# Two-layer block: gated short convolution, differential attention, squared-ReLU MLPs

A Trainium2 kernel in raw Bass, and a series of changes to it. Each change is traced through the code, then its result is given.

SP streams weight slabs into the two slots of `w_raw`; ScalarE copies each into a ring of four `w_hi` slots, VectorE subtracts to form `w_lo`, and TensorE issues three matmuls per chunk from the two halves. After the convolution layer, the first MLP and the attention, the last MLP runs over `NQ = 4` quarters of eight up units each. Its down projection is formed as seven products per quarter, whose operands are blocks, or sums and differences of blocks: `s_sum` builds the latter for the activations, `t_sum` for the weights in `b_raw`. VectorE adds every product from PSUM into `x_tok`, and SP stores the finished parts. Counting semaphores order everything: `s_whi` and `s_wlo` for weight halves, `s_xhi` and `s_xlo` for activation halves, `s_dp` for products and `s_dv` for additions.

## The inputs

The reference program's inputs, by name, type and shape:

~~~text
x: float32 [1, 512, 1024]
a_norm: float32 [1, 1024]
a_w_in: float32 [1, 1024, 3072]
a_conv: float32 [1, 3, 1024]
a_w_out: float32 [1, 1024, 1024]
kv_norm: float32 [1024]
w_kv: float32 [1024, 2048]
k_norm: float32 [64]
b_norm: float32 [1, 1024]
w_q: float32 [1, 1024, 1024]
q_norm: float32 [1, 64]
lam_q1: float32 [1, 64]
lam_k1: float32 [1, 64]
lam_q2: float32 [1, 64]
lam_k2: float32 [1, 64]
sub_norm: float32 [1, 128]
w_o: float32 [1, 1024, 1024]
mlp_norm: float32 [2, 1024]
w_up: float32 [2, 1024, 4096]
w_down: float32 [2, 4096, 1024]
~~~

## The kernel

This version passes the check below. Parts that the changes do not touch are left out, as marked.

~~~python
import math
from contextlib import ExitStack
import concourse.bass as bass
from concourse import mybir
F32 = mybir.dt.float32
F32R = mybir.dt.float32r
BF16 = mybir.dt.bfloat16
ALU = mybir.AluOpType
ACT = mybir.ActivationFunctionType
AX_X = mybir.AxisListType.X
P = 128
T = 512
TB = T // P
D = 1024
KC = D // P
NQ = 4
H = 8
HD = 64
EPS = 1e-6
NEG = -1e30
LAM_INIT = 0.8 - 0.6 * math.exp(-0.3 * 1)
SLAB = 1024
N_PAR = 12
RAW = 2
RING = 4
AHEAD = 2
ACC = 4
BC, STAT = 6, 7
B_AT, B_O, B_T, B_Q = 4, 5, 6, 7
KV_BANKS = 6
Q_BANK = (4, 5, 0, 1, B_Q, B_Q, B_Q, B_Q)
QT_BANK = (B_T, B_O, B_T, B_O, B_T, B_T, B_T, B_T)
STEPS = 4 * H
WO_FILL = {(3, 1): (0,), (3, 2): (1,), (4, 1): (2,), (5, 1): (3,), (6, 1): (4,), (7, 1): (5,)}
WO_EARLY = {(2, 3): 0, (3, 3): 1, (4, 2): 2, (5, 2): 3}
K_T_AFTER = 7
X_BANK = (4, 5, 6, 7, 2, 3, 4, 5)
WO_BANK = (B_Q, 1, 2, 3, 0, 1, 2, 3)
WO_SPLITS = ((4, 5), (), (6,), (7,), (), (), (8,), (), (9,))
N_IN, N_OUT = 24, 8
S_IN = 0
S_OUT = S_IN + N_IN
S_MLP0 = S_OUT + N_OUT
S_KV = S_MLP0 + NQ * 16
S_Q = S_KV + 16
S_WO = S_Q + H
S_MLP1 = S_WO + 8
S_END = S_MLP1 + NQ * 16
# ... lines 49 to 51 left out
def slot(n):
    return n % RING
def freed(n):
    return n - RING + 1 if n >= RING else 0
PRODUCTS = 7
PER_Q = 8 + 2 * PRODUCTS
RA, RB, RC = (4, 5), (6, 7), (2, 3)
CHAIN = (RA, RC, RB, RA, RB, RA, RA)
FRESH = (True, True, True, False, False, False, False)
C_PART = ((0, 0), (0, 0), (1, 1), (0, 1), (0, 1), (1, 1), (1, 0))
ADDED = (0, 5, 1, 2, 3, 4, 6)
def added(q, p, tb):
    return 14 * q + 2 * ADDED[p] + tb + 1
def entry(q, e):
    return S_MLP1 + PER_Q * q + e
def at_start(i):
    return isinstance(i, int) and i == 0
def build(nc, x, a_norm, a_w_in, a_conv, a_w_out, kv_norm, w_kv, k_norm, b_norm, w_q, q_norm,
          lam_q1, lam_k1, lam_q2, lam_k2, sub_norm, w_o, mlp_norm, w_up, w_down, out):
    with ExitStack() as ctx:
        def sb(name, shape, dt=F32):
            return ctx.enter_context(nc.sbuf_tensor(name, shape, dt))
        def sem(name):
            return ctx.enter_context(nc.semaphore(name))
# ... lines 76 to 78 left out
        with nc.sbuf_tensor("ah", [P, 16, T], F32R) as ah:
# ... lines 80 to 115 left out
        ps = ctx.enter_context(nc.psum_tensor("ps", [P, 8, T], F32))
# ... lines 117 to 149 left out
        s_whi = sem("s_whi")
        s_wlo = sem("s_wlo")
        s_used = sem("s_used")
        s_acc = sem("s_acc")
# ... lines 154 to 187 left out
        s_qlo = sem("s_qlo")
        s_S = sem("s_S")
        s_mx = sem("s_mx")
        s_exp = sem("s_exp")
# ... lines 192 to 207 left out
        s_xhi = sem("s_xhi")
        s_xlo = sem("s_xlo")
        s_dp = sem("s_dp")
        s_dv = sem("s_dv")
        s_fT = sem("s_fT")
        s_fc = sem("s_fc")
# ... lines 214 to 225 left out
        def _(sp):
            def load(n, src, off=0):
                if n >= RAW:
                    sp.wait_ge(s_wlo, off + n - RAW + 1)
                dst = w_raw[:, n % RAW, :].rearrange("p (k c) -> p k c", k=src.shape[1])
                sp.dma_start(dst, src).then_inc(s_raw[n % RAW], 16)
            def small(dst, src):
                sp.dma_start(dst, src).then_inc(s_par, 16)
            def cols(w, c):
                return w[:, :, c * P:(c + 1) * P]
            def load_x(c2):
                two = slice(c2 * 2 * P, (c2 + 1) * 2 * P)
                sp.dma_start(x_tok[:, :, two], x_d[:, :, two]).then_inc(s_x[c2], 16)
            load_x(0)
            sp.dma_start(w_raw[:, 0, 0:4 * P].rearrange("p (k c) -> p k c", k=4),
                         win_d[:, 0:4, KC * P:(KC + 1) * P]).then_inc(s_w0, 16)
            load_x(1)
            sp.dma_start(w_raw[:, 0, 4 * P:8 * P].rearrange("p (k c) -> p k c", k=4),
                         win_d[:, 4:8, KC * P:(KC + 1) * P]).then_inc(s_raw[0], 16)
            load_x(2)
            load_x(3)
            for j in range(KC):
                for i, part in enumerate((1, 2, 0)):
                    if j or i:
                        load(S_IN + 3 * j + i, cols(win_d, part * KC + j))
                    if j == 0 and i == 2:
                        with nc.allow_non_contiguous_dma(reason="conv taps: one float a feature"):
                            sp.dma_start(conv[:, :, :], a_conv.rearrange("l w (k p) -> p (l w) k", p=P)).then_inc(s_conv, 16)
                if j == 2:
                    with nc.allow_non_contiguous_dma(reason="gains: one float a feature"):
# ... lines 256 to 269 left out
            def mlp(layer, base):
                with sp.Fori(0, NQ) as q:
                    for j in range(8):
                        load(base + j, up_d[layer][:, :, bass.ds(q * D + j * P, P)], q * 16)
                    for m in range(8):
                        load(base + 8 + m, dn_d[layer][:, bass.ds(q * KC, KC), m * P:(m + 1) * P], q * 16)
# ... lines 276 to 282 left out
            def load_up(q, j):
                n = S_MLP1 + 8 * q + j
                if j >= 2:
                    sp.wait_ge(s_wlo, entry(q, j - 1))
                else:
                    sp.wait_ge(s_wlo, entry(q - 1, 7 + j) if q else n - 1)
                sp.dma_start(w_raw[:, n % RAW, :].rearrange("p (k c) -> p k c", k=KC),
                             up_d[1][:, :, q * D + j * P:q * D + (j + 1) * P]).then_inc(s_raw[n % RAW], 16)
            def load_down(q, part):
                if q:
                    sp.wait_ge(s_wlo, entry(q - 1, (22, 12, 20, 18)[part]))
                k0, n0 = q * KC + 4 * (part % 2), T * (part // 2)
                for i in range(2):
                    sp.dma_start(b_raw[:, 2 * part + i, :].rearrange("p (k c) -> p k c", k=2),
                                 dn_d[1][:, k0 + 2 * i:k0 + 2 * i + 2, n0:n0 + T]).then_inc(s_b[part], 16)
            for m in range(KC):
                if m == 6:
                    sp.wait_ge(s_S, STEPS)
                    for part in (0, 2, 3, 1):
                        load_down(0, part)
                load(S_WO + m, cols(wo_d, m))
            for q in range(NQ):
                load_up(q, 0)
                load_up(q, 1)
                if q:
                    for part in (1, 3, 2, 0):
                        load_down(q, part)
                for j in range(2, 8):
                    load_up(q, j)
            for p in (4, 5, 1, 6):
                half, nh = C_PART[p]
                for tb in range(2):
                    t = 2 * half + tb
                    sp.wait_ge(s_dv, added(NQ - 1, p, tb))
                    sp.dma_start(out_d[:, t, nh * T:(nh + 1) * T], x_tok[:, t, nh * T:(nh + 1) * T]).then_inc(s_out, 16)
            sp.wait_ge(s_out, 16 * KC)
        @block.gpsimd
        def _(pool):
            nc.gpsimd.memset(ident[:], 0.0).then_inc(s_zero, 1)
            nc.gpsimd.memset(maskb[:], 0.0).then_inc(s_zero, 1)
            pool.wait_ge(s_zero, 2)
            nc.gpsimd.affine_select(out=ident[:], in_=ident[:], compare_op=ALU.not_equal, fill=1.0, base=0,
                                    pattern=[[-1, P]], channel_multiplier=1).then_inc(s_zero, 1)
            nc.gpsimd.affine_select(out=maskb[:], in_=maskb[:], compare_op=ALU.is_ge, fill=NEG, base=0,
                                    pattern=[[-1, P]], channel_multiplier=1).then_inc(s_zero, 1)
            nc.gpsimd.memset(mhalf[:], -0.5).then_inc(s_zero, 1)
            def norm(i):
                if i > NORM_A:
                    pool.wait_ge(s_nst, i)
                    nc.gpsimd.memset(sqsum, 0.0).then_inc(s_zero, 1)
                    pool.wait_ge(s_zero, 5 + i)
                    for m in range(KC):
                        pool.wait_ge(s_sq, 8 * i + m + 1)
                        nc.gpsimd.tensor_tensor(sqsum, sqsum, sqb[m % 2], ALU.add).then_inc(s_add, 1)
                        pool.wait_ge(s_add, 8 * i + m + 1)
                pool.wait_ge(s_nms, i + 1)
                nc.gpsimd.tensor_tensor(rcol[:, i, :], nms[:, i, :], mhalf[:, 0:TB], ALU.pow).then_inc(s_nrc, 1)
            norm(NORM_A)
            norm(NORM_M0)
            norm(NORM_B)
            def q_power(u):
                pool.wait_ge(s_qms, u + 1)
                nc.gpsimd.tensor_tensor(qpw[:, u, :], qms[:, u, :], mhalf[:, 0:8], ALU.pow).then_inc(s_qrs, 1)
            def out_power(h):
                pool.wait_ge(s_oms, h + 1)
                if h:
                    pool.wait_ge(s_on, h)
                nc.gpsimd.tensor_tensor(ors[:], oms[:], mhalf[:, 0:TB], ALU.pow).then_inc(s_ors, 1)
            for g in range(2):
                pool.wait_ge(s_kms, g + 1)
                nc.gpsimd.tensor_tensor(k_rs[:, g, :], k_ms[:, g, :], mhalf[:], ALU.pow).then_inc(s_krs, 1)
            for u in range(5):
                q_power(u)
            for h in range(H):
                if h:
                    out_power(h - 1)
                if h < 3:
                    q_power(5 + h)
            out_power(H - 1)
            norm(NORM_M1)
        @block.tensor
        def _(pe):
            def wait_slab(n, off=0):
                pe.wait_ge(s_wlo, off + n + 1)
            def wait_acc(u, off=0):
                if u >= ACC:
                    pe.wait_ge(s_acc, off + u - ACC + 1)
            def product(bank, n, src, ks, wait_chunk=None):
                s = slot(n)
                for k in ks:
                    if wait_chunk is not None:
                        wait_chunk(k)
                    for i, (w, half) in enumerate(((w_hi, 0), (w_hi, 1), (w_lo, 0))):
                        last = nc.tensor.matmul(ps[:, bank, :], w[:, s, k * P:(k + 1) * P], src(half, k),
                                                start=(k == 0 and i == 0), stop=(k == KC - 1 and i == 2))
                return last
            def operand(i):
                return lambda half, k: h_of[i][:, half, k, :]
            def chunks_of(i):
                return lambda k: pe.wait_ge(s_lo, 8 * i + k + 1)
            def dense(n, u, i, first=False):
                wait_acc(u)
                wait_slab(n)
                product(u % ACC, n, operand(i), range(KC), chunks_of(i) if first else None).then_inc(s_used, 1)
            def norm_sums(i):
                pe.wait_ge(s_add, 8 * (i + 1))
                for t in range(TB):
                    last = nc.tensor.matmul(ps[:, STAT, 2 * t:2 * t + 2], sqsum[:, t * P:(t + 1) * P], ones2[:],
                                            start=True, stop=True)
                last.then_inc(s_nst, 1)
            def spread(bank, col, done):
                for t in range(TB):
                    last = nc.tensor.matmul(ps[:, bank, t * P:(t + 1) * P], col(t), ident[:], start=True, stop=True)
                last.then_inc(done, 1)
            def norm_spread(i):
                pe.wait_ge(s_nrc, i + 1)
                spread(BC, lambda t: rcol[:, i, t:t + 1].to_broadcast([P, P]), s_nbc)
            def transpose_x(c):
                pe.wait_ge(s_x[c // 2], 16)
                if c >= 6:
                    pe.wait_ge(s_xa, c - 5)
                    pe.wait_ge(s_lo, c - 5)
                for t in range(TB):
                    last = nc.tensor.transpose(ps[:, X_BANK[c], t * P:(t + 1) * P], x_tok[:, t, c * P:(c + 1) * P], ident[:])
                last.then_inc(s_xt, 1)
            def first_slab(k):
                if k == 0:
                    pe.wait_ge(s_w0lo, 1)
                if k == 4:
                    wait_slab(S_IN)
                return product(0, S_IN, operand(I_A), (k,), chunks_of(I_A))
# ... lines 414 to 429 left out
            for n in range(1, N_IN):
                if n in (2, 3):
                    pe.wait_ge(s_xa, n + 1)
                if n == 3:
# ... lines 434 to 436 left out
                    product(3, S_IN + 3, operand(I_A), range(4, KC)).then_inc(s_used, 1)
                else:
                    dense(S_IN + n, U_IN + n, I_A)
                if n == 2:
# ... lines 441 to 443 left out
            def mlp(layer, base, ubase, inp, norm):
                def quarter(q, first=False, last=False):
                    for j in range(8):
                        wait_acc(ubase + j, q * 16)
                        wait_slab(base + j, q * 16)
                        product((ubase + j) % ACC, base + j, operand(inp), range(KC),
                                chunks_of(inp) if first and j == 0 else None).then_inc(s_used, 1)
                        if first and j == 0:
                            norm_sums(norm)
                        if first and j == 1:
                            norm_spread(norm)
                    for m in range(8):
                        wait_acc(ubase + 8 + m, q * 16)
                        wait_slab(base + 8 + m, q * 16)
                        def act_chunk(k):
                            pe.wait_ge(s_alo, q * 8 + (32 * layer + k + 1))
                        product((ubase + m) % ACC, base + 8 + m, lambda half, k: ah[:, 8 * half + k, :],
                                range(KC), act_chunk if m == 0 else None).then_inc(s_used, 1)
                quarter(0, first=True)
                with pe.Fori(1, NQ - 1) as q:
                    quarter(q)
                quarter(NQ - 1, last=True)
            def tokens_T(m):
                if m >= 2:
                    pe.wait_ge(s_fc, m - 1)
                for t in range(TB):
                    last = nc.tensor.transpose(ps[:, RA[m % 2], t * P:(t + 1) * P], xT[:, m, t * P:(t + 1) * P], ident[:])
                last.then_inc(s_fT, 1)
            def up_unit(q, j):
                v = 8 * q + j
                if v < 4:
                    wait_acc(U_MLP1 + v)
                else:
                    pe.wait_ge(s_up, v - 3)
                if q and j in (2, 3):
                    pe.wait_ge(s_dv, added(q - 1, 1, j - 2))
                pe.wait_ge(s_wlo, entry(q, j + 1))
                s_ = entry(q, j) % RING
                for k in range(KC):
                    if v == 0:
                        pe.wait_ge(s_lo, 8 * I_M1 + k + 1)
                    for i, (w, half) in enumerate(((w_hi, 0), (w_hi, 1), (w_lo, 0))):
                        last = nc.tensor.matmul(ps[:, v % 4, :], w[:, s_, k * P:(k + 1) * P], h1[:, half, k, :],
                                                start=(k == 0 and i == 0), stop=(k == KC - 1 and i == 2))
                last.then_inc(s_used, 1)
            def down_product(q, p):
                pe.wait_ge(s_wlo, entry(q, 10 + 2 * p))
                pe.wait_ge(s_xlo, PRODUCTS * q + p + 1)
                op = a_op[(PRODUCTS * q + p) % 4]
                for tb in range(2):
                    if p == 0 and q:
                        pe.wait_ge(s_dv, added(q - 1, 6, tb))
                    elif p == 0:
                        pe.wait_ge(s_fc, KC)
                    elif p == 1:
                        pe.wait_ge(s_up, 8 * q + 8)
                    elif p == 2 and q:
                        pe.wait_ge(s_dv, added(q - 1, 4, tb))
                    elif p == 2:
                        pe.wait_ge(s_rB, 3)
                    else:
                        pe.wait_ge(s_dv, added(q, (0, 2, 3, 5)[p - 3], tb))
                    for k in range(4):
                        s_ = entry(q, 8 + 2 * p + k // 2) % RING
                        cols = slice((k % 2) * T, (k % 2 + 1) * T)
                        for i, (half, w) in enumerate(((0, w_hi), (0, w_lo), (1, w_hi))):
                            last = nc.tensor.matmul(ps[:, CHAIN[p][tb], :], op[half][:, k, tb * P:(tb + 1) * P], w[:, s_, cols],
                                                    start=(FRESH[p] and k == 0 and i == 0), stop=(k == 3 and i == 2),
                                                    skip_group_check=not FRESH[p])
                    last.then_inc(s_dp, 1)
            def mlp1():
                for q in range(NQ):
                    for j in range(8):
                        up_unit(q, j)
                        if q == 0:
# ... lines 519 to 522 left out
                            tokens_T(j)
                    for p in range(PRODUCTS):
                        down_product(q, p)
            mlp(0, S_MLP0, U_MLP0, I_M0, NORM_M0)
            def transpose_k(h):
                pe.wait_ge(s_kn, TB * (h // 4 + 1))
                if h >= 2:
                    pe.wait_ge(s_kg, h - 1)
                for t in range(TB):
                    last = nc.tensor.transpose(ps[:, BC + h % 2, t * P:(t + 1) * P],
                                               kv[:, h, t * P:(t + 1) * P], ident[:])
                last.then_inc(s_kT, 1)
            for n in range(20):
                g, kk = n // 4, n % 4
                wait_slab(S_KV + n)
                s = slot(S_KV + n)
                tok = h2 if g < 4 else h1
                for t in range(TB):
                    use = 4 * g + t
# ... lines 542 to 546 left out
                    for k2 in range(2):
# ... lines 548 to 550 left out
                        if g == 4 and t == 0:
                            pe.wait_ge(s_lo, 8 * I_Q + k + 1)
                        for i, (half, w) in enumerate(((0, w_hi), (0, w_lo), (1, w_hi))):
                            last = nc.tensor.matmul(ps[:, use % KV_BANKS, :], tok[:, half, k, t * P:(t + 1) * P],
                                                    w[:, s, k2 * T:(k2 + 1) * T],
                                                    start=(k == 0 and i == 0), stop=(k == KC - 1 and i == 2))
# ... lines 557 to 563 left out
            def project(u, ks):
# ... lines 565 to 569 left out
                for k in ks:
                    n = S_Q + 4 + k // 2
                    wait_slab(n)
                    for i, (half, w) in enumerate(((0, w_hi), (0, w_lo), (1, w_hi))):
                        last = nc.tensor.matmul(ps[:, B_Q, :], h1[:, half, k, t * P:(t + 1) * P],
                                                w[:, slot(n), (k % 2) * T:(k % 2 + 1) * T],
                                                start=(k == 0 and i == 0), stop=(k == KC - 1 and i == 2))
# ... lines 577 to 580 left out
            def queries_T(u):
# ... lines 582 to 584 left out
                elif u == 1:
                    pe.wait_ge(s_qsq, 4)
                else:
                    pe.wait_ge(s_qlo, u - 1 if u < 4 else u)
                if u >= 6:
                    pe.wait_ge(s_lo, 8 * I_O + u - 5)
# ... lines 591 to 594 left out
            def scores(m):
# ... lines 596 to 609 left out
                for c in range(2):
                    last = nc.tensor.matmul(ps[:, 2 * b + c, i * P:(i + 1) * P], identb[:], maskb[:], start=False, stop=True)
                last.then_inc(s_S, 1)
            def weights_T(n):
                pe.wait_ge(s_at, n + 1)
                if n:
                    pe.wait_ge(s_ev, n)
                for j in range(n % 4 + 1):
                    last = nc.tensor.transpose(ps[:, B_AT, j * P:(j + 1) * P], a_buf[n % 2][:, j * P:(j + 1) * P], ident[:])
                last.then_inc(s_T, 1)
            def values(n):
                h, i = divmod(n, 4)
                pe.wait_ge(s_ev, n + 1)
                if i == 0 and h:
                    pe.wait_ge(s_oc, 2 * h)
                for j in range(i + 1):
                    last = nc.tensor.matmul(ps[:, B_O, i * P:(i + 1) * P], a_T[n % 2][:, j * P:(j + 1) * P],
                                            v_all[:, j, h * P:(h + 1) * P], start=(j == 0), stop=(j == i))
                last.then_inc(s_pv, 1)
# ... lines 629 to 637 left out
            def project_out(m, ks):
                if 0 in ks:
                    wait_slab(S_WO + m)
                return product(WO_BANK[m], S_WO + m, operand(I_O), ks, chunks_of(I_O))
# ... lines 642 to 649 left out
            queries_T(3)
            for n in range(STEPS):
                h, i = divmod(n, 4)
                if n + 2 < STEPS:
                    scores(n + 2)
                if h < 3 and i < 3:
# ... lines 656 to 660 left out
                if (h, i) == (H - 1, 2):
                    pe.wait_ge(s_exp, 2 * STEPS - 2)
                    project_out(1, range(0, 3))
                if (h, i) == (H - 1, 3):
# ... lines 665 to 671 left out
                weights_T(n)
            pe.wait_ge(s_exp, 2 * STEPS)
            project_out(1, range(5, 6))
            project_out(2, range(0, 2))
# ... lines 676 to 690 left out
        def _(act):
            with nc.allow_non_contiguous_dma(reason="gains: one float a feature"):
                act.dma_start(gains[:, g_a, :], a_norm.rearrange("l (k p) -> p (l k)", p=P)).then_inc(s_gain_a, 16)
            def split(n, off=0):
                act.wait_ge(s_raw[n % RAW], off * (16 // RAW) + 16 * (n // RAW + 1))
                if freed(n):
                    act.wait_ge(s_used, off + freed(n))
                nc.scalar.activation(w_hi[:, slot(n), :], w_raw[:, n % RAW, :], ACT.Copy).then_inc(s_whi, 1)
            def chunk_hi(i, m, g):
                nc.scalar.activation(h_of[i][:, 0, m, :], xT[:, m, :], ACT.Copy, scale=gains[:, g, m:m + 1]).then_inc(s_hi, 1)
            def square(i, m):
                if 8 * i + m >= 2:
                    act.wait_ge(s_add, 8 * i + m - 1)
                nc.scalar.activation(sqb[m % 2], xT[:, m, :], ACT.Square).then_inc(s_sq, 1)
            def row_scales(count):
                act.wait_ge(s_nbc, count)
                nc.scalar.activation(rB[:], ps[:, BC, :], ACT.Copy).then_inc(s_rB, 1)
            def x_hi(c):
                act.wait_ge(s_xt, c + 1)
                nc.scalar.activation(h1[:, 0, c, :], ps[:, X_BANK[c], :], ACT.Copy, scale=gains[:, g_a, c:c + 1]).then_inc(s_hi, 1)
            def x_copy(c):
                act.wait_ge(s_lo, c + 1)
                nc.scalar.activation(xT[:, c, :], ps[:, X_BANK[c], :], ACT.Copy).then_inc(s_xa, 1)
# ... lines 714 to 758 left out
            def mlp(layer, base, ubase, count, after):
                def quarter(q, first=False, last=False):
                    for j in range(8):
                        split(base + j + AHEAD, q * 16)
                        if first and j == 1:
                            row_scales(count)
                        for jj in ((0, 1) if j == 1 else () if j == 0 else (j,)):
                            act.wait_ge(s_r, q * 8 + (32 * layer + jj + 1))
                            nc.scalar.activation(ah[:, jj, :], mix[jj % 2], ACT.Square).then_inc(s_ahi, 1)
# ... lines 768 to 773 left out
                quarter(0, first=True)
                with act.Fori(1, NQ - 1) as q:
                    quarter(q)
                quarter(NQ - 1, last=True)
            def after0(m):
                act.wait_ge(s_acc, U_MLP0 + 56 + m + 1)
                chunk_hi(I_KV, m, g_kv)
                square(NORM_B, m)
# ... lines 782 to 803 left out
            def take_q(u):
                if u in (3, 7):
                    act.wait_ge(s_used, S_Q + u + 1)
                else:
                    act.wait_ge(s_qp, u + 1 if u < 3 else u)
                if u >= 4:
                    act.wait_ge(s_qn, (1, 2, 5, 6)[u - 4])
# ... lines 811 to 814 left out
            def q_hi(u):
                act.wait_ge(s_qT, u + 1)
                g, t = divmod(u, 4)
                nc.scalar.activation(h2[:, 0, 4 * g:4 * g + 4, t * P:(t + 1) * P],
                                     ps[:, QT_BANK[u], :].rearrange("p (h q) -> p h q", h=4), ACT.Copy,
                                     scale=hgs[:, 0:1]).then_inc(s_qhi, 1)
# ... lines 821 to 832 left out
            def evacuate(n):
                act.wait_ge(s_T, n + 1)
                if n >= 2:
                    act.wait_ge(s_pv, n - 1)
                kw = (n % 4 + 1) * P
                nc.scalar.activation(a_T[n % 2][:, 0:kw], ps[:, B_AT, 0:kw], ACT.Copy).then_inc(s_ev, 1)
            def copy_o(h):
                act.wait_ge(s_pv, 4 * h + 4)
                if h:
                    act.wait_ge(s_oT, h)
                    act.wait_ge(s_oms, h)
                nc.scalar.activation(o_sb, ps[:, B_O, :], ACT.Copy).then_inc(s_oc, 1)
                nc.scalar.activation(o_sq, ps[:, B_O, :], ACT.Square).then_inc(s_oc, 1)
            def out_hi(h):
                act.wait_ge(s_oT, h + 1)
                nc.scalar.activation(h2[:, 0, h, :], ps[:, B_T, :], ACT.Copy, scale=hgs[:, 2:3]).then_inc(s_hi, 1)
# ... lines 849 to 860 left out
            q_hi(3)
            for n in range(STEPS):
                h, i = divmod(n, 4)
                if n + 1 < STEPS:
                    exps(n + 1)
                if i == 0 and h:
# ... lines 867 to 886 left out
            def raw_up(q, j):
                n = S_MLP1 + 8 * q + j
                act.wait_ge(s_raw[n % RAW], 16 * (n // RAW + 1))
                return w_raw[:, n % RAW, :]
            def raw_down(q, e):
                p, i = divmod(e - 8, 2)
                if p in (0, 1, 4):
                    act.wait_ge(s_b[(0, 1, 0, 0, 3)[p]], 32 * (q + 1))
                else:
                    act.wait_ge(s_tsum, 8 * q + (0, 0, 0, 2, 0, 4, 6)[p] + i + 1)
                return b_src[p][:, i, :]
            def ring_free(q, e):
                e -= RING
                if e < 0:
                    q, e = q - 1, e + PER_Q
                if q < 0:
                    act.wait_ge(s_used, S_MLP1 + e - PER_Q + 1)
                elif e < 8:
                    act.wait_ge(s_used, S_MLP1 + 8 * q + e + 1)
                else:
                    act.wait_ge(s_dp, 14 * q + 2 * ((e - 8) // 2) + 2)
            def hi(q, e):
                src = raw_up(q, e) if e < 8 else raw_down(q, e)
                ring_free(q, e)
                nc.scalar.activation(w_hi[:, entry(q, e) % RING, :], src, ACT.Copy).then_inc(s_whi, 1)
            def copy_x(m):
                act.wait_ge(s_fT, m + 1)
                nc.scalar.activation(x_tok[:, :, m * P:(m + 1) * P], ps[:, RA[m % 2], :].rearrange("p (t c) -> p t c", t=TB),
                                     ACT.Copy).then_inc(s_fc, 1)
            def squared(q, j):
                act.wait_ge(s_up, 8 * q + j + 1)
                if q:
                    act.wait_ge(s_xlo, PRODUCTS * q)
                nc.scalar.activation(xT[:, j, :], r_up[j % 2], ACT.Square).then_inc(s_asq, 1)
            def a_hi(q, p, ks=slice(0, 4)):
                if PRODUCTS * q + p >= 4:
                    act.wait_ge(s_dp, 2 * (PRODUCTS * q + p - 3))
                if p in (2, 3, 4, 5):
                    act.wait_ge(s_ssum, 5 * q + (3, 4, 5, 1)[p - 2])
                else:
                    act.wait_ge(s_asq, 8 * q + (4 if p == 0 else 8 if p == 6 else 4 + ks.stop))
                nc.scalar.activation(a_op[(PRODUCTS * q + p) % 4][0][:, ks, :], a_src[p][:, ks, :], ACT.Copy).then_inc(s_xhi, 1)
            for q in range(NQ):
                for j in range(8):
                    if j < 6:
                        hi(q, j + 2)
                    else:
                        hi(q, j + 3)
                    if q == 0 and j == 1:
                        row_scales(3)
                    if q == 0 and j:
                        copy_x(j - 1)
                    if j:
                        squared(q, j - 1)
                    if q == 0 and j == 7:
                        copy_x(7)
                    if j == 4:
                        a_hi(q, 0)
                    if j == 5:
                        hi(q, 8)
                    if j == 6:
                        a_hi(q, 1, slice(0, 2))
                hi(q, 11)
                squared(q, 7)
                a_hi(q, 1, slice(2, 4))
                a_hi(q, 2)
                a_hi(q, 3)
                for p in range(1, PRODUCTS):
                    if p < PRODUCTS - 1:
                        hi(q, 10 + 2 * p)
                        hi(q, 11 + 2 * p)
                    elif q < NQ - 1:
                        hi(q + 1, 0)
                        hi(q + 1, 1)
                    if p == 2:
                        a_hi(q, 4)
                        a_hi(q, 5)
                    if p == 3:
                        a_hi(q, 6)
        @block.vector
        def _(dve):
            V = nc.vector
            mixed = [0]
            def mix_step(ins):
                mixed[0] += 1
                ins.then_inc(s_mix, 1)
                dve.wait_ge(s_mix, mixed[0])
            def split(n, off=0):
                dve.wait_ge(s_whi, off + n + 1)
                V.tensor_tensor(w_lo[:, slot(n), :], w_raw[:, n % RAW, :], w_hi[:, slot(n), :].bitcast(F32),
                                ALU.subtract).then_inc(s_wlo, 1)
            def chunk_lo(i, m, g):
                dve.wait_ge(s_hi, 8 * i + m + 1)
                V.scalar_tensor_tensor(h_of[i][:, 1, m, :], xT[:, m, :], gains[:, g, m:m + 1],
                                       h_of[i][:, 0, m, :].bitcast(F32), ALU.mult, ALU.subtract).then_inc(s_lo, 1)
            def residual(n, bank, m, off=0):
                dve.wait_ge(s_used, off + n + 1)
                V.tensor_tensor(xT[:, m, :], ps[:, bank, :], xT[:, m, :], ALU.add).then_inc(s_acc, 1)
            def mean_squares(i):
                dve.wait_ge(s_nst, i + 1)
                V.tensor_scalar(nms[:, i, :], ps[:, STAT, 0:2 * TB].rearrange("p (t c) -> p t c", c=2)[:, :, 0], 1.0 / D, EPS,
                                ALU.mult, ALU.add).then_inc(s_nms, 1)
# ... lines 989 to 993 left out
            def x_lo(c):
                dve.wait_ge(s_hi, c + 1)
                V.scalar_tensor_tensor(h1[:, 1, c, :], ps[:, X_BANK[c], :], gains[:, g_a, c:c + 1],
                                       h1[:, 0, c, :].bitcast(F32), ALU.mult, ALU.subtract).then_inc(s_lo, 1)
# ... lines 998 to 1004 left out
            V.tensor_tensor(w_lo[:, 0, 4 * P:8 * P], w_raw[:, 0, 4 * P:8 * P], w_hi[:, 0, 4 * P:8 * P].bitcast(F32),
                            ALU.subtract).then_inc(s_wlo, 1)
            for c in range(2, KC):
                x_lo(c)
            split(1)
            split(2)
            for m in range(KC):
# ... lines 1012 to 1014 left out
                if m == 0:
                    V.tensor_copy(sqsum, sqb[0]).then_inc(s_add, 1)
                else:
                    V.tensor_tensor(sqsum, sqsum, sqb[m % 2], ALU.add).then_inc(s_add, 1)
                dve.wait_ge(s_add, m + 1)
            cr, u, t0, br = mix[0], work[:, U0:U0 + T + 2], mix[1], mix[4]
            for n in range(N_IN):
# ... lines 1022 to 1035 left out
                elif n % 3 == 1:
# ... lines 1037 to 1040 left out
                    mix_step(V.scalar_tensor_tensor(t0, u[:, 2:T + 2], conv[:, 2, j:j + 1], t0, ALU.mult, ALU.add))
                else:
                    V.tensor_tensor(br, acc, rB[:], ALU.mult).then_inc(s_acc, 1)
                    dve.wait_ge(s_acc, n + 1)
# ... lines 1045 to 1059 left out
            def mlp(layer, base, ubase, norm, scales, after):
# ... lines 1061 to 1071 left out
                def quarter(q, first=False, last=False):
                    for j in range(8):
# ... lines 1074 to 1076 left out
                        if first and j == 1:
                            dve.wait_ge(s_rB, scales)
                        for jj in ((0, 1) if j == 1 else () if j == 0 else (j,)):
                            unit(jj, q)
                    for m in range(8):
# ... lines 1082 to 1087 left out
                quarter(0, first=True)
                with dve.Fori(1, NQ - 1) as q:
                    quarter(q)
                quarter(NQ - 1, last=True)
            def after0(m):
                dve.wait_ge(s_acc, U_MLP0 + 56 + m + 1)
                chunk_lo(I_KV, m, g_kv)
# ... lines 1095 to 1147 left out
            def q_stats(u):
                t = u % 4
                dve.wait_ge(s_qsq, 2 * u + 2)
                V.tensor_reduce(qsum[:, u % 2, :], q_sq[u % 2].rearrange("p (c d) -> p c d", d=HD), AX_X,
                                ALU.add).then_inc(s_qst, 1)
                dve.wait_ge(s_qst, u + 1)
                V.tensor_scalar(qms[:, u, :], qsum[:, u % 2, :], r2[:, t:t + 1], EPS, ALU.mult, ALU.add).then_inc(s_qms, 1)
# ... lines 1155 to 1163 left out
            def q_lo(u):
                g, t = divmod(u, 4)
                dve.wait_ge(s_qhi, u + 1)
                V.scalar_tensor_tensor(h2[:, 1, 4 * g:4 * g + 4, t * P:(t + 1) * P],
                                       ps[:, QT_BANK[u], :].rearrange("p (h q) -> p h q", h=4), hgs[:, 0:1],
                                       h2[:, 0, 4 * g:4 * g + 4, t * P:(t + 1) * P].bitcast(F32),
                                       ALU.mult, ALU.subtract).then_inc(s_qlo, 1)
            def row_max(m):
                b = m % 2
                kw = (m % 4 + 1) * P
                dve.wait_ge(s_S, m + 1)
                if m >= 2:
                    dve.wait_ge(s_exp, 2 * m - 2)
                V.tensor_reduce(nmax[:, b, :], ps[:, 2 * b:2 * b + 2, 0:kw], AX_X, ALU.max, negate=True).then_inc(s_mx, 1)
# ... lines 1178 to 1200 left out
            def out_norm(h):
                dve.wait_ge(s_ors, h + 1)
                o_rows = o_sb.rearrange("p (t e) -> p t e", t=TB)
                V.tensor_tensor(o_rows, o_rows, ors[:].unsqueeze(2).to_broadcast([P, TB, P]), ALU.mult).then_inc(s_on, 1)
            def out_lo(h):
                dve.wait_ge(s_hi, 8 * I_O + h + 1)
                V.scalar_tensor_tensor(h2[:, 1, h, :], ps[:, B_T, :], hgs[:, 2:3], h2[:, 0, h, :].bitcast(F32),
                                       ALU.mult, ALU.subtract).then_inc(s_lo, 1)
# ... lines 1209 to 1227 left out
            q_stats(4)
            for n in range(STEPS):
                h, i = divmod(n, 4)
                if i == 0 and h >= 2:
                    out_lo(h - 2)
                if n + 2 < STEPS:
                    row_max(n + 2)
                if i == 1 and h:
                    out_ms(h - 1)
                if n + 1 < STEPS:
                    weights(n + 1)
                if i == 1 and h < 4:
# ... lines 1240 to 1260 left out
            def lo(q, e):
                src = w_raw[:, (S_MLP1 + 8 * q + e) % RAW, :] if e < 8 else b_src[(e - 8) // 2][:, e % 2, :]
                slot_ = entry(q, e) % RING
                dve.wait_ge(s_whi, entry(q, e + 1))
                V.tensor_tensor(w_lo[:, slot_, :], src, w_hi[:, slot_, :].bitcast(F32), ALU.subtract).then_inc(s_wlo, 1)
            def rectified(q, j):
                v = 8 * q + j
                dve.wait_ge(s_used, S_MLP1 + v + 1)
                if v >= 2:
                    dve.wait_ge(s_asq, v - 1)
                V.scalar_tensor_tensor(r_up[j % 2], ps[:, v % 4, :], 0.0, rB[:], ALU.max, ALU.mult).then_inc(s_up, 1)
            def t_sum(q, i, half):
                n = 8 * q + 2 * i + half
                if i == 0:
                    dve.wait_ge(s_b[0], 32 * (q + 1))
                    dve.wait_ge(s_b[2], 32 * (q + 1))
                elif i == 1:
                    dve.wait_ge(s_b[3], 32 * (q + 1))
                    dve.wait_ge(s_tsum, 8 * q + half + 1)
                elif i == 3:
                    dve.wait_ge(s_b[1], 32 * (q + 1))
                    dve.wait_ge(s_tsum, 8 * q + 2 + half + 1)
                    dve.wait_ge(s_wlo, entry(q, 9 + half))
                out_, x_, y_ = ((t1, q12, q11), (t2, q22, t1), (q12, q22, q12), (q11, q21, t2))[i]
                V.tensor_tensor(out_[:, half, :], x_[:, half, :], y_[:, half, :], ALU.subtract).then_inc(s_tsum, 1)
            def s_sum(q, which):
                if which == 3:
                    dve.wait_ge(s_asq, 8 * q + 4)
                    V.tensor_tensor(s_3, a_11, a_21, ALU.subtract).then_inc(s_ssum, 1)
                elif which in ("1a", "1b"):
                    ks = slice(0, 2) if which == "1a" else slice(2, 4)
                    dve.wait_ge(s_asq, 8 * q + 4 + ks.stop)
                    V.tensor_tensor(s_1[:, ks, :], a_21[:, ks, :], a_22[:, ks, :], ALU.add).then_inc(s_ssum, 1)
                elif which == 2:
                    dve.wait_ge(s_ssum, 5 * q + 3)
                    V.tensor_tensor(s_2, s_1, a_11, ALU.subtract).then_inc(s_ssum, 1)
                else:
                    dve.wait_ge(s_ssum, 5 * q + 4)
                    dve.wait_ge(s_xlo, PRODUCTS * q + 3)
                    V.tensor_tensor(s_1, a_12, s_2, ALU.subtract).then_inc(s_ssum, 1)
            a_split = [0]
            def a_lo(q, p, ks=slice(0, 4)):
                op = a_op[(PRODUCTS * q + p) % 4]
                a_split[0] += 1
                dve.wait_ge(s_xhi, a_split[0])
                ins = V.tensor_tensor(op[1][:, ks, :], a_src[p][:, ks, :], op[0][:, ks, :].bitcast(F32), ALU.subtract)
                if ks.stop == 4:
                    ins.then_inc(s_xlo, 1)
            def add_product(q, p, tb):
                half, nh = C_PART[p]
                part = x_tok[:, 2 * half + tb, nh * T:(nh + 1) * T]
                dve.wait_ge(s_dp, 14 * q + 2 * p + tb + 1)
                if q == 0 and p == 0:
                    dve.wait_ge(s_fc, KC)
                if p in (1, 4, 5):
                    dve.wait_ge(s_dv, added(q, {1: 0, 4: 3, 5: 2}[p], tb))
                elif q:
                    dve.wait_ge(s_dv, added(q - 1, {0: 1, 2: 5, 3: 4, 6: 6}[p], tb))
                V.tensor_tensor(part, ps[:, CHAIN[p][tb], :], part, ALU.add).then_inc(s_dv, 1)
            def add_pair(q, p):
                add_product(q, p, 0)
                add_product(q, p, 1)
            for q in range(NQ):
                for j in range(8):
                    if q == 0 and j == 0:
# ... lines 1326 to 1332 left out
                    if j < 6:
                        lo(q, j + 2)
                    else:
                        lo(q, j + 3)
                    if j in (1, 2, 3):
# ... lines 1338 to 1376 left out
                add_product(q, 5, 1)
                if q < NQ - 1:
                    lo(q + 1, 0)
                    lo(q + 1, 1)
                add_pair(q, 1)
            add_pair(NQ - 1, 6)
_INS = ["x", "a_norm", "a_w_in", "a_conv", "a_w_out", "kv_norm", "w_kv", "k_norm", "b_norm", "w_q", "q_norm",
        "lam_q1", "lam_k1", "lam_q2", "lam_k2", "sub_norm", "w_o", "mlp_norm", "w_up", "w_down"]
def kernel(**inputs):
# ... lines 1386 to 1390 left out
    for name in _INS:
        a = np.ascontiguousarray(inputs[name])
        arrays[f"in_{name}"] = a
        args.append(nc.dram_tensor(f"in_{name}", a.shape, mybir.dt.from_np(a.dtype), kind="ExternalInput").ap())
    out = nc.dram_tensor("out_x", (1, T, D), F32, kind="ExternalOutput").ap()
# ... lines 1396 to 1399 left out
~~~

## The check

Each version is built for the chip and then run in the instruction-level simulator with its race detector on. The run must end, and the outputs must be finite and agree with the reference within bounds. A version can fail by a data race (a PSUM bank conflict among them), a semaphore race, a deadlock, NaN or inf, wrong values, a read of memory that it has not written, or a refusal by the build. The simulator fills memory that was never written with NaN and refuses most reads of bytes that still belong to an earlier tile.

## Change 1, to the kernel above

~~~diff
--- before.py
+++ after.py
@@ -958,11 +958,8 @@
                     elif q < NQ - 1:
                         hi(q + 1, 0)
                         hi(q + 1, 1)
-                    if p == 2:
-                        a_hi(q, 4)
-                        a_hi(q, 5)
-                    if p == 3:
-                        a_hi(q, 6)
+                    if p + 2 < PRODUCTS:
+                        a_hi(q, p + 2)
         @block.vector
         def _(dve):
             V = nc.vector
@@ -1280,7 +1277,6 @@
                 elif i == 3:
                     dve.wait_ge(s_b[1], 32 * (q + 1))
                     dve.wait_ge(s_tsum, 8 * q + 2 + half + 1)
-                    dve.wait_ge(s_wlo, entry(q, 9 + half))
                 out_, x_, y_ = ((t1, q12, q11), (t2, q22, t1), (q12, q22, q12), (q11, q21, t2))[i]
                 V.tensor_tensor(out_[:, half, :], x_[:, half, :], y_[:, half, :], ALU.subtract).then_inc(s_tsum, 1)
             def s_sum(q, which):
~~~

The change has the ScalarE loop call `a_hi(q, p + 2)` for each `p` from 1 to 4, and drops the `s_wlo` wait from `t_sum`. Two things are to be checked: whether each `s_xhi` count that `a_lo` waits for belongs to the `a_hi` whose output it reads, and whether `t_sum` with `i == 3` writes `q11` only after `lo` of entries 8 and 9 has read it.

Ahead of the `p` loop ScalarE still runs `a_hi(q, 3)`, and at `p == 1` the new line runs `a_hi(q, p + 2)`, which is `a_hi(q, 3)` again. Quarter 0 raises `s_xhi` nine times instead of eight. Count 6, which `a_hi(0, 4)` reached in the version it starts from, now comes from the repeat, so an `a_lo` waiting for 6 is released before its operand exists. That is a fault, but the repeat stands behind `hi(0, 12)`, whose `ring_free` waits for `s_dp` 2, the end of product 0.

The write into `q11` needs no product. `lo(0, 8)` reads half 0 of `q11` and raises `s_wlo` to 137. The version it starts from waited for 137 in `t_sum(0, 3, 0)` on the same queue, so `lo(0, 8)` is issued earlier. The waits left are `s_b[1]` at 32 and `s_tsum` at 3, the count of `t_sum(0, 1, 0)`. Neither counts `lo`, no printed line puts `t_sum(0, 1, 0)` behind `lo(0, 8)` so that its count would cover the read, and issue order is not completion. Overwriting `q11` is unordered with that read: a data race.

Verdict: it fails with a data race.

Result: the version failed with a data race.

~~~text
RaceCondition: Single-core race (core 0)
WRITE(b_raw) without proper synchronization with prior op READ(b_raw) which is DVE instruction #673, but this WRITE is only synchronized with DVE instructions through #671.
Prior Instruction I-9154 : DVE TensorTensor wait:S[s_whi]>=137 out=[dt.float32r@w_lo_set:[[4096, 128], [1, 1024]]] in=[dt.float32@b_raw_set:[[8192, 128], [1, 1024]], dt.float32@w_hi_set:[[4096, 128], [1, 1024]]] op=AluOpType.subtract  update:S[s_wlo]++1
Current Instruction I-9164 : DVE TensorTensor wait:S[s_tsum]>=3 out=[dt.float32@b_raw_set:[[8192, 128], [1, 1024]]] in=[dt.float32@b_raw_set+2048:[[8192, 128], [1, 1024]], dt.float32@kv_set+6144:[[8192, 128], [1, 1024]]] op=AluOpType.subtract  update:S[s_tsum]++1
~~~

## Change 2, to the kernel above

~~~diff
--- before.py
+++ after.py
@@ -476,7 +476,7 @@
                 else:
                     pe.wait_ge(s_up, v - 3)
                 if q and j in (2, 3):
-                    pe.wait_ge(s_dv, added(q - 1, 1, j - 2))
+                    pe.wait_ge(s_dv, 14 * (q - 1) + j + 1)
                 pe.wait_ge(s_wlo, entry(q, j + 1))
                 s_ = entry(q, j) % RING
                 for k in range(KC):
@@ -490,9 +490,10 @@
                 pe.wait_ge(s_wlo, entry(q, 10 + 2 * p))
                 pe.wait_ge(s_xlo, PRODUCTS * q + p + 1)
                 op = a_op[(PRODUCTS * q + p) % 4]
+                done = 14 * q + 1
                 for tb in range(2):
                     if p == 0 and q:
-                        pe.wait_ge(s_dv, added(q - 1, 6, tb))
+                        pe.wait_ge(s_dv, done + tb - 2)
                     elif p == 0:
                         pe.wait_ge(s_fc, KC)
                     elif p == 1:
~~~

The change rewrites two `s_dv` waits on the tensor engine, in `up_unit` and in `down_product`, as counts computed in place instead of through `added`. Two things are to be checked: whether `add_product` of product 1 has read banks `RC` before `up_unit` overwrites them, and whether the count in `down_product` is the one that product 6 of the previous quarter reaches.

`up_unit(q, 2)` and `up_unit(q, 3)` write banks 2 and 3, the pair `RC` that `add_product(q - 1, 1, tb)` reads while raising `s_dv` to 14(q-1)+11 and 14(q-1)+12. The new counts are 14(q-1)+3 and 14(q-1)+4, too low to cover those reads. The next line still waits: `pe.wait_ge(s_wlo, entry(q, j + 1))`, which is 128+22q+3 for `j` 2, reached by `lo(q, 2)`, and one more for `j` 3, reached by `lo(q, 3)`. On the vector queue `add_pair(q - 1, 1)` closes quarter `q - 1`, and `lo(q, 2)` belongs to `j == 0` of quarter `q`. The PSUM page of the Trainium skill has that queue as strict FIFO and an attached increment as firing on completion. Both banks have been read before the overwrite.

Product 6 of the previous quarter raises `s_dv` to 14(q-1)+12+tb+1, which is 14q-1+tb. The new `done + tb - 2` is 14q+1+tb-2, the same number for both `tb`. Banks `RA` are held exactly as long.

Verdict: it passes the check.

Result: the version passed the check.

## Change 3, to the kernel above

~~~diff
--- before.py
+++ after.py
@@ -304,16 +304,17 @@
             for q in range(NQ):
                 load_up(q, 0)
                 load_up(q, 1)
-                if q:
-                    for part in (1, 3, 2, 0):
-                        load_down(q, part)
+                if q == 0:
+                    sp.wait_ge(s_S, STEPS)
+                for part in (1, 3, 2, 0):
+                    load_down(q, part)
                 for j in range(2, 8):
                     load_up(q, j)
-            for p in (4, 5, 1, 6):
+            for p, done in ((1, 0), (4, 1), (5, 2), (6, 3)):
                 half, nh = C_PART[p]
                 for tb in range(2):
                     t = 2 * half + tb
-                    sp.wait_ge(s_dv, added(NQ - 1, p, tb))
+                    sp.wait_ge(s_dv, 14 * (NQ - 1) + 2 * p + tb + 1)
                     sp.dma_start(out_d[:, t, nh * T:(nh + 1) * T], x_tok[:, t, nh * T:(nh + 1) * T]).then_inc(s_out, 16)
             sp.wait_ge(s_out, 16 * KC)
         @block.gpsimd
~~~

The change runs `load_down` in every pass of the quarter loop, `q == 0` included, and reorders the final stores with `s_dv` counts taken from `p`. Two things are to be checked: whether `b_raw` and the `s_b` counts hold the quarter that their readers expect, and whether each store of `x_tok` waits for the last `add_product` into the part it sends.

At `m == 6` SP loads the four parts of quarter 0, and the new loop loads the same bytes again. Each `s_b[part]` then stands at 64, so quarter 1's waits for `32 * (q + 1)` pass one load early: a fault in the counts. ScalarE's read in `hi(q, 8)` stays covered. It runs behind `hi(q, 7)`, whose `s_raw` wait counts a load that SP issues after `load_down`. Both span 128 partitions on 16 engines, and the DMA page of the Trainium skill says an engine's increment lands after its earlier writes.

For the last quarter the base count is 14 × 3 = 42. Products 0 and 1 both add into part (0, 0), and `ADDED` places product 1 sixth, so `add_product(3, 1, 0)` raises `s_dv` to 53. The first store, `p` 1 with `tb` 0, waits for 42+2+0+1 = 45, the count of product 2. It sends `x_tok[:, 0, 0:512]` with product 1 missing. `add_product(3, 1, 0)` waits for `s_dp` and `s_dv` 43, never `s_out`, and overwrites the part the DMA reads: a data race.

Verdict: it fails with a data race.

Result: the version failed with a data race.

~~~text
RaceCondition: Single-core race (core 0)
WRITE(kv) without proper synchronization with prior op READ(kv) that updates s_out to 16, but this WRITE only waited on s_out >= 0. The prior op is SDMA packets on HWDGE queue of SP (qSPDynamicHW) engines 0,1,2,3,4,5,6,7,8,9,10,11,12,13,14,15 (#218 on engine 0).
Prior Instruction I-454 :  SP DMACopy wait:S[s_dv]>=45 out=[dt.float32@out_x_set:[[1024, 128], [1, 512]]] in=[dt.float32@kv_set:[[8192, 128], [1, 512]]] queue=qSPDynamicHW mode=Copy oob_is_err=True cce_op=AluOpType.bypass single_packet=False ant_dge_precooked=True  update:S[s_out]+=16
Current Instruction I-9724 : DVE TensorTensor wait:S[s_dv]>=43 out=[dt.float32@kv_set:[[8192, 128], [1, 512]]] in=[dt.float32@ps_set+1024:[[4096, 128], [1, 512]], dt.float32@kv_set:[[8192, 128], [1, 512]]] op=AluOpType.add  update:S[s_dv]++1
~~~
